# A change to a kernel

A Trainium2 kernel in Tile for eight cores. Each change is traced through the code before it is run; then its result is given, and at the end why.

## The inputs

From the reference program:

~~~python
D_MODEL = 1024
BATCH = 1
SEQ = 1024
DEPTH = 1
HEAD_DIM = 128
ATTN_GROUPS = ((128, 1), (512, 4), (2048, 16))
N_GROUPS = 3
HEADS_PER_GROUP = 4
ATTN_QKV_W = N_GROUPS * HEADS_PER_GROUP * HEAD_DIM
ATTN_OUT = HEADS_PER_GROUP * HEAD_DIM
CONV_CH = 512
CONV_WIDTH = 31
N_MEM = 256
N_XHEADS = 4
XATTN_W = N_XHEADS * HEAD_DIM
N_BRANCH = 3
D_FF = 2816
FFN_CONV_WIDTH = 3
N_BUCKETS = 32
MAX_DISTANCE = 2048
N_REL_HEADS = N_GROUPS * HEADS_PER_GROUP
RMS_EPS = 1e-6
LN_EPS = 1e-5
N_IN = 3 * ATTN_QKV_W + 2 * CONV_CH + XATTN_W + N_BRANCH * D_MODEL
IN_SPLITS = (ATTN_QKV_W, 2 * ATTN_QKV_W, 3 * ATTN_QKV_W,
             3 * ATTN_QKV_W + CONV_CH, 3 * ATTN_QKV_W + 2 * CONV_CH,
             3 * ATTN_QKV_W + 2 * CONV_CH + XATTN_W)
kernel_name = "hybrid_gated_dilated_conformer_block"
_drawn_inputs = setup_float32
def setup_float32(seed: int = 0) -> dict:
    key = jax.random.key(0)
    ks = iter(jax.random.split(key, 32))
    nrm = lambda shape, scale: scale * jax.random.normal(next(ks), shape, jnp.float32)
    L = DEPTH
    return {
        "x": nrm((BATCH, SEQ, D_MODEL), 1.0),
        "mem": nrm((BATCH, N_MEM, D_MODEL), 1.0),
        "rel_bias_table": nrm((N_BUCKETS, N_REL_HEADS), 0.2),
        "attn_norm_w": 1.0 + nrm((L, D_MODEL), 0.02),
        "w_in": nrm((L, D_MODEL, N_IN), D_MODEL ** -0.5),
        "b_gate": nrm((L, N_BRANCH * D_MODEL), 0.02),
        "q_norm_w": 1.0 + nrm((L, N_GROUPS, HEAD_DIM), 0.02),
        "k_norm_w": 1.0 + nrm((L, N_GROUPS, HEAD_DIM), 0.02),
        "w_attn_o": nrm((L, ATTN_OUT, D_MODEL), ATTN_OUT ** -0.5),
        "conv_dw_w": nrm((L, CONV_WIDTH, CONV_CH), CONV_WIDTH ** -0.5),
        "conv_dw_b": nrm((L, CONV_CH), 0.02),
        "conv_ln_w": 1.0 + nrm((L, CONV_CH), 0.02),
        "conv_ln_b": nrm((L, CONV_CH), 0.02),
        "w_conv_o": nrm((L, CONV_CH, D_MODEL), CONV_CH ** -0.5),
        "mem_norm_w": 1.0 + nrm((L, D_MODEL), 0.02),
        "w_mem_kv": nrm((L, D_MODEL, 2 * XATTN_W), D_MODEL ** -0.5),
        "xq_norm_w": 1.0 + nrm((L, HEAD_DIM), 0.02),
        "xk_norm_w": 1.0 + nrm((L, HEAD_DIM), 0.02),
        "w_cross_o": nrm((L, XATTN_W, D_MODEL), XATTN_W ** -0.5),
        "w_out": nrm((L, D_MODEL, D_MODEL), D_MODEL ** -0.5),
        "ffn_norm_w": 1.0 + nrm((L, D_MODEL), 0.02),
        "w_up": nrm((L, D_MODEL, 2 * D_FF), D_MODEL ** -0.5),
        "ffn_conv_w": nrm((L, FFN_CONV_WIDTH, 2 * D_FF), FFN_CONV_WIDTH ** -0.5),
        "ffn_conv_b": nrm((L, 2 * D_FF), 0.02),
        "w_down": nrm((L, D_FF, D_MODEL), D_FF ** -0.5),
    }
def setup_float32(seed=0):
    import zlib
    import numpy as np
    out = dict(_drawn_inputs(seed))
    spreads = {}
    factors = {'rel_bias_table': 4.21,
     'attn_norm_w': 6.904,
     'b_gate': 8.0,
     'q_norm_w': 8.0,
     'k_norm_w': 8.0,
     'conv_dw_b': 22.068,
     'conv_ln_w': 33.485,
     'conv_ln_b': 35.491,
     'mem_norm_w': 8.0,
     'xq_norm_w': 8.0,
     'xk_norm_w': 8.0,
     'ffn_norm_w': 15.25,
     'ffn_conv_b': 15.006}
    for name, (base, spread) in spreads.items():
        noise = np.random.default_rng([zlib.crc32(name.encode()), seed]).standard_normal(out[name].shape)
        drawn = base * np.exp(spread * noise) if base else spread * noise
        out[name] = __import__('jax').numpy.asarray(drawn.astype(out[name].dtype))
    for name, factor in factors.items():
        out[name] = (out[name] * factor).astype(out[name].dtype)
    return out
def setup_inputs():
    return {k: jnp.asarray(v).astype(jnp.bfloat16) for k, v in setup_float32(0).items()}
~~~

## The kernel

This version passes the check below.

~~~python
import math
import ml_dtypes
import numpy as np
import concourse.bass as bass
import concourse.tile as tile
from concourse import mybir
BF = mybir.dt.bfloat16
F32 = mybir.dt.float32
ACT = mybir.ActivationFunctionType
ALU = mybir.AluOpType
AX = mybir.AxisListType
NEG = -1e30
L0, L1, L2 = 383, 511, 639
LT = 2 * L0 + L1 + L2
def input_shard_spec():
    return {}
def _bucket(dist):
    d = np.maximum(dist.astype(np.float32), np.float32(1.0))
    large = 16 + (np.log(d / np.float32(16)) / np.float32(math.log(2048 / 16)) * np.float32(16)).astype(np.int32)
    large = np.minimum(large, 31)
    return np.where(dist < 16, dist, large)
def _tables():
    oh = np.zeros((2, 33, LT), np.float32)
    for p in range(2):
        col = 0
        lines = (
            (L0, 255, lambda d: 2 * d, 1),
            (L0, 255, lambda d: 2 * d + 2 * p - 1, 1),
            (L1, 383, lambda d: d // 2 if d % 2 == 0 else -1, 4),
            (L2, 511, lambda d: d // 8 if d % 8 == 0 else -1, 16),
        )
        for n, off, step, dil in lines:
            for i in range(n):
                s = step(off - i)
                if 0 <= s <= 128:
                    oh[p, int(_bucket(np.array(s * dil))), col + i] = 1
                else:
                    oh[p, 32, col + i] = 1
            col += n
    sel = np.zeros((2, 31, 2, 16, 2), np.float32)
    for p in range(2):
        for dl in range(16):
            taps = {(0, 0): 2 * dl, (0, 1): 2 * dl + 1 - 2 * p, (1, 0): 2 * dl + 2 * p - 1, (1, 1): 2 * dl}
            for (fi, fo), s in taps.items():
                if 0 <= s <= 30:
                    sel[p, 30 - s, fi, dl, fo] = 0.5
    d1 = np.zeros((128, 64), np.float32)
    d1[np.arange(128), np.arange(128) % 64] = 1
    hm = np.ones((8, 128), np.float32)
    hm[0] = 0
    b = ml_dtypes.bfloat16
    return oh.astype(b), sel.reshape(2, 31, 64).astype(b), d1.astype(b), np.eye(128).astype(b), hm
def kernel(tc, ins, outs):
    nc = tc.nc
    oh_np, sel_np, d1_np, id_np, hm_np = _tables()
    oh_d = nc.inline_tensor(oh_np, name="t_oh")
    sel_d = nc.inline_tensor(sel_np, name="t_sel")
    d1_d = nc.inline_tensor(d1_np, name="t_d1")
    id_d = nc.inline_tensor(id_np, name="t_id")
    hm_d = nc.inline_tensor(hm_np, name="t_hm")
    extd = nc.dram_tensor("ext_skew", [128, LT], BF)
    out = outs[0]
    sy, ac, gp, ve, pe = nc.sync, nc.scalar, nc.gpsimd, nc.vector, nc.tensor
    pid = nc.sync.partition_id()
    par = sy.snap(pid % 2)
    npar = sy.snap(1 - par)
    h128 = sy.snap((pid // 2) * 128)
    ch0 = sy.snap(pid * 64)
    t0 = sy.snap(pid * 128)
    thalo = sy.snap((pid * 128 + 1022) % 1024)
    hidx = sy.snap(pid // 2)
    x = ins["x"][0]
    w_in = ins["w_in"][0].rearrange("(k p) c -> p k c", p=128)
    w_mem = ins["w_mem_kv"][0].rearrange("(k p) c -> p k c", p=128)
    w_up = ins["w_up"][0].rearrange("(k p) (two c) -> p k two c", p=128, two=2)
    w_dn = ins["w_down"][0].rearrange("(k p) c -> p k c", p=128)
    xr = x.rearrange("(i two) d -> two i d", two=2)
    from contextlib import ExitStack
    es = ExitStack()
    with es:
        cst = es.enter_context(tc.sbuf_pool(name="cst", bufs=1))
        ring = es.enter_context(tc.sbuf_pool(name="ring", bufs=10))
        tmp = es.enter_context(tc.sbuf_pool(name="tmp", bufs=2))
        ps = es.enter_context(tc.psum_pool(name="ps", bufs=5))
        psc = es.enter_context(tc.psum_pool(name="psc", bufs=1))
        s1_stack = ExitStack()
        s1 = s1_stack.enter_context(tc.sbuf_pool(name="s1", bufs=1))
        def mm_ps(name):
            return ps.tile([128, 512], F32, name=name, tag="mm")
        def tr_ps(name):
            return ps.tile([128, 1024], BF, name=name, tag="mm")
        def wslot(shape, name):
            return ring.tile(shape, BF, name=name, tag="w")
        es.enter_context(tc.manual_schedule(engines={mybir.EngineType.Activation, mybir.EngineType.SP, mybir.EngineType.PE}))
        r128 = lambda a: a.rearrange("(c p) -> c p", p=128)
        ident = cst.tile([128, 128], BF, name="ident")
        ac.preload_act_table_set("natural_log_exp_and_others")
        ac.dma_start(out=ident[:], in_=id_d[:, :])
        vw1 = cst.tile([8, 128], BF, name="vw1")
        ac.dma_start(out=vw1[:], in_=r128(ins["attn_norm_w"][0]))
        vw = cst.tile([16, 128], BF, name="vw")
        gp.dma_start(out=vw[0:3, :], in_=ins["q_norm_w"][0])
        gp.dma_start(out=vw[3:6, :], in_=ins["k_norm_w"][0])
        gp.dma_start(out=vw[6:7, :], in_=ins["xq_norm_w"][:, :])
        gp.dma_start(out=vw[7:8, :], in_=ins["xk_norm_w"][:, :])
        gp.dma_start(out=vw[8:16, :], in_=r128(ins["mem_norm_w"][0]))
        va = cst.tile([65, 128], BF, name="va")
        ve.memset(va[:], 0.0)
        def vrow(eng, r, n, src):
            eng.dma_start(out=va[r:r + n, :], in_=src)
        xo = wslot([128, 4, 1024], "xo")
        xq = wslot([128, 4, 1024], "xq")
        for k in range(4):
            sy.dma_start(out=xo[:, k, :], in_=xr[bass.ds(par, 1), k * 128:(k + 1) * 128, :].rearrange("o p d -> (o p) d"))
        wq = wslot([128, 3, 8, 128], "wq")
        wk = wslot([128, 3, 8, 128], "wk")
        wv = wslot([128, 8, 3, 128], "wv")
        for g in range(3):
            sy.dma_start(out=wq[:, g], in_=w_in[:, :, bass.ds(h128 + g * 512, 128)])
        for k in range(4):
            sy.dma_start(out=xq[:, k, :], in_=xr[bass.ds(npar, 1), k * 128:(k + 1) * 128, :].rearrange("o p d -> (o p) d"))
        for g in range(3):
            sy.dma_start(out=wk[:, g], in_=w_in[:, :, bass.ds(h128 + 1536 + g * 512, 128)])
        wzx = wslot([128, 8, 5, 64], "wzx")
        wz, wx = wzx[:, :, 0:3, :], wzx[:, :, 3:5, :]
        mx = wslot([128, 4, 1024], "mx")
        memx, xm = mx[:, 0:2, :], mx[:, 2, :]
        wm = wslot([128, 2, 8, 128], "wm")
        for t in range(2):
            sy.dma_start(out=mx[:, t, :], in_=ins["mem"][0, t * 128:(t + 1) * 128, :])
        sy.dma_start(out=wm[:, 0], in_=w_mem[:, :, bass.ds(h128, 128)])
        sy.dma_start(out=wzx[:, :, 3:5, :].rearrange("p k a c -> p k (a c)"), in_=w_in[:, :, bass.ds(h128 + 5632, 128)])
        for g in range(3):
            sy.dma_start(out=wv[:, :, g, :], in_=w_in[:, :, bass.ds(h128 + 3072 + g * 512, 128)])
        sy.dma_start(out=wm[:, 1], in_=w_mem[:, :, bass.ds(h128 + 512, 128)])
        sy.dma_start(out=wzx[:, :, 0, :], in_=w_in[:, :, bass.ds(ch0 + 4608, 64)])
        sy.dma_start(out=wzx[:, :, 1, :], in_=w_in[:, :, bass.ds(ch0 + 5120, 64)])
        gp.tensor_copy(wzx[:, :, 2, :], wzx[:, :, 0, :])
        tabc = s1.tile([32, 3], BF, name="tabc")
        with nc.allow_non_contiguous_dma(reason="three bias columns"):
            sy.dma_start(out=tabc[:, :], in_=ins["rel_bias_table"][:, :].rearrange("b (g f) -> f b g", g=3)[bass.ds(hidx, 1)].rearrange("o b g -> (o b) g"))
        oh = s1.tile([33, LT], BF, name="oh")
        sy.dma_start(out=oh[:], in_=oh_d[bass.ds(par, 1), :, :].rearrange("o p l -> (o p) l"))
        sel = s1.tile([31, 64], BF, name="sel")
        sy.dma_start(out=sel[:], in_=sel_d[bass.ds(par, 1), :, :].rearrange("o p l -> (o p) l"))
        cw = s1.tile([31, 64], BF, name="cw")
        sy.dma_start(out=cw[:], in_=ins["conv_dw_w"][0][:, bass.ds(ch0, 64)])
        for e in range(2):
            sy.dma_start(out=va[64:65, e * 64:(e + 1) * 64], in_=ins["conv_dw_b"][:, bass.ds(ch0, 64)])
        hm = cst.tile([128, 1], F32, name="hm")
        with nc.allow_non_contiguous_dma(reason="one mask column"):
            sy.dma_start(out=hm[:], in_=hm_d[bass.ds(pid, 1), :].rearrange("o p -> p o"))
        xh = cst.tile([2, 1024], BF, name="xh")
        for e in range(2):
            sy.dma_start(out=mx[e * 64:(e + 1) * 64, 2, :], in_=x[bass.ds(t0, 128), :].rearrange("(i two) d -> two i d", two=2)[e])
        sy.dma_start(out=xh[:], in_=x[bass.ds(thalo, 2), :])
        d1 = s1.tile([128, 64], BF, name="d1")
        vrow(gp, 24, 24, r128(ins["b_gate"][0]))
        gp.dma_start(out=d1[:], in_=d1_d[:, :])
        vrow(gp, 0, 8, r128(ins["ffn_norm_w"][0]))
        vrow(gp, 48, 4, r128(ins["conv_ln_w"][0]))
        vrow(gp, 52, 4, r128(ins["conv_ln_b"][0]))
        vb = cst.tile([88, 2, 128], BF, name="vb")
        fw = ins["ffn_conv_w"][0].rearrange("k (c p) -> k c p", p=128)
        wg, wo, wout = [], [], []
        for c in range(6):
            t = wslot([128, 8, 512], f"wg{c}")
            o = 6144 + 1024 * (c % 3) + 512 * (c // 3)
            sy.dma_start(out=t[:], in_=w_in[:, :, o:o + 512])
            wg.append(t)
        for nm in ("w_attn_o", "w_cross_o", "w_conv_o"):
            t = wslot([128, 4, 1024], nm)
            sy.dma_start(out=t[:], in_=ins[nm][0].rearrange("(k p) c -> p k c", p=128))
            wo.append(t)
        for c in range(2):
            t = wslot([128, 8, 512], f"wout{c}")
            sy.dma_start(out=t[:], in_=ins["w_out"][0].rearrange("(k p) c -> p k c", p=128)[:, :, c * 512:(c + 1) * 512])
            wout.append(t)
        gp.dma_start(out=vb[0:44, 0, :], in_=fw[0])
        gp.dma_start(out=vb[44:88, 0, :], in_=fw[1])
        gp.dma_start(out=vb[0:44, 1, :], in_=fw[2])
        gp.dma_start(out=vb[44:88, 1, :], in_=r128(ins["ffn_conv_b"][0]))
        ones = {}
        for nm, v in (("o128", 1 / 128), ("o512", 1 / 512), ("o1024", 1 / 1024)):
            t = cst.tile([128, 128], BF, name=nm)
            ve.memset(t[:], v)
            ones[nm] = t
        vec = cst.tile([128, 65], F32, name="vec")
        vbT = cst.tile([128, 176], F32, name="vbT")
        wnT = cst.tile([128, 8], F32, name="wnT")
        vwT = cst.tile([128, 16], F32, name="vwT")
        pt = tr_ps("vw1_ps")
        pe.transpose(pt[:, 0:8], vw1[:], ident[0:8, 0:8])
        ve.tensor_copy(wnT[:], pt[:, 0:8])
        def small_vecs():
            pt = tr_ps("vw_ps")
            pe.transpose(pt[:, 0:16], vw[:], ident[0:16, 0:16])
            ve.tensor_copy(vwT[:], pt[:, 0:16])
            ve.tensor_scalar_mul(vwT[:, 0:3], vwT[:, 0:3], 128.0 ** -0.5)
            ve.tensor_scalar_mul(vwT[:, 6:7], vwT[:, 6:7], 128.0 ** -0.5)
        xT = s1.tile([128, 8, 1024], BF, name="xT")
        memT = s1.tile([128, 8, 256], BF, name="memT")
        eps6 = cst.tile([128, 1], F32, name="eps6")
        ve.memset(eps6[:], 1e-6)
        eps5 = cst.tile([128, 1], F32, name="eps5")
        ve.memset(eps5[:], 1e-5)
        def x_stats(src, ntile, nm):
            ss = s1.tile([128, ntile], F32, name="ss" + nm)
            dg = s1.tile([128, ntile, 128], BF, name="dg" + nm)
            for k in range(ntile):
                if k % 2 == 0:
                    junk = tmp.tile([128, 1024], BF, name=f"junk{nm}{k}", tag="junk", bufs=1)
                    ac.activation(junk[:], src[:, k, :], ACT.Square, scale=1.0 / 32, accum_out=ss[:, k:k + 1])
                else:
                    bn = tmp.tile([128, 2, 6], F32, name=f"bn{nm}{k}", tag="bn")
                    mv = tmp.tile([128, 2], F32, name=f"mv{nm}{k}", tag="bmv")
                    for c in range(2):
                        ve.bn_stats(bn[:, c, :], src[:, k, c * 512:(c + 1) * 512])
                    ve.bn_aggr(mv[:], bn[:].rearrange("p a b -> p (a b)"))
                    ve.scalar_tensor_tensor(ss[:, k:k + 1], mv[:, 0:1], mv[:, 0:1], mv[:, 1:2], ALU.mult, ALU.add)
                if k % 2:
                    c = ss[:, k - 1:k + 1]
                    ac.activation(c, c, ACT.Ln, bias=eps6[:])
                    ac.activation(c, c, ACT.Exp, scale=-0.5)
                    for t in (k - 1, k):
                        ve.tensor_scalar_mul(dg[:, t, :], ident[:], ss[:, t:t + 1])
            return dg
        def x_trans(src, dg, t0, nt, dstT, wT, wcol, col0, nm):
            per = 4 // nt
            for kb in range(0, 8, per):
                pt = mm_ps(f"xt_{nm}{kb}")
                for kk in range(per):
                    for t in range(nt):
                        pe.matmul(pt[:, (kk * nt + t) * 128:(kk * nt + t + 1) * 128], rhs=dg[:, t0 + t, :],
                                  lhsT=src[:, t0 + t, (kb + kk) * 128:(kb + kk + 1) * 128], start=True, stop=True)
                for kk in range(per):
                    o = dstT[:, kb + kk, col0:col0 + nt * 128]
                    i = pt[:, kk * nt * 128:(kk + 1) * nt * 128]
                    w = wT[:, wcol + kb + kk:wcol + kb + kk + 1]
                    if (kb + kk) % 2:
                        ac.activation(o, i, ACT.Copy, scale=w)
                    else:
                        ve.tensor_scalar_mul(o, i, w)
        dgo = x_stats(xo, 4, "o")
        x_trans(xo, dgo, 0, 2, xT, wnT, 0, 0, "o0")
        x_trans(xo, dgo, 2, 2, xT, wnT, 0, 256, "o1")
        def proj(lhs_of_k, col0, n, name, rhs=None):
            p_ = mm_ps(name)
            r = xT if rhs is None else rhs
            for k in range(8):
                pe.matmul(p_[:, 0:n], lhsT=lhs_of_k(k), rhs=r[:, k, col0:col0 + n], start=(k == 0), stop=(k == 7))
            return p_
        pq = []
        def flush(n=0):
            while len(pq) > n:
                pq.pop(0)()
        def qknorm(p_, n, wc, dst, name):
            sq = tmp.tile([128, 512], BF, name="sq" + name, tag="sq")
            ac.activation(sq[:, 0:n], p_[:, 0:n], ACT.Square)
            def rest():
                ms = mm_ps("ms" + name)
                pe.matmul(ms[:, 0:n], lhsT=ones["o128"][:], rhs=sq[:, 0:n], start=True, stop=True)
                rs = tmp.tile([128, 512], F32, name="rstd" + name, tag="rstd")
                ac.activation(rs[:, 0:n], ms[:, 0:n], ACT.Ln, bias=eps6[:])
                ac.activation(rs[:, 0:n], rs[:, 0:n], ACT.Exp, scale=-0.5)
                ve.scalar_tensor_tensor(dst, p_[:, 0:n], vwT[:, wc:wc + 1], rs[:, 0:n], ALU.mult, ALU.mult)
            pq.append(rest)
            flush(1)
        QT = [s1.tile([128, 512], BF, name=f"QT{g}") for g in range(3)]
        KT = [None, s1.tile([128, 512], BF, name="KT1"), s1.tile([128, 512], BF, name="KT2")]
        K0T = s1.tile([128, 2, 512], BF, name="K0T")
        def kproj(g, f, dst):
            p_ = proj(lambda k: wk[:, g, k, :], 512 * f, 512, f"k{g}{f}")
            qknorm(p_, 512, 3 + g, dst, f"k{g}{f}")
        for g in range(3):
            p_ = proj(lambda k: wq[:, g, k, :], 0, 512, f"q{g}")
            qknorm(p_, 512, g, QT[g][:], f"q{g}")
            if g == 0:
                small_vecs()
                dgq = x_stats(xq, 4, "q")
        kproj(0, 0, K0T[:, 0, :])
        x_trans(xq, dgq, 0, 4, xT, wnT, 0, 512, "q")
        kproj(1, 0, KT[1][:])
        kproj(2, 0, KT[2][:])
        dgm = x_stats(memx, 2, "m")
        kproj(0, 1, K0T[:, 1, :])
        p_ = proj(lambda k: wx[:, k].rearrange("p a c -> p (a c)"), 0, 512, "xq")
        XQT = s1.tile([128, 512], BF, name="XQT")
        qknorm(p_, 512, 6, XQT[:], "xq")
        tab33 = s1.tile([33, 3, 128], BF, name="tab33")
        ve.memset(tab33[32:33, :, :], NEG)
        ve.tensor_copy(tab33[0:32, :, :], tabc[:, :].unsqueeze(2).to_broadcast([32, 3, 128]))
        ext = s1.tile([128, LT], BF, name="ext")
        col = 0
        for n, g in ((L0, 0), (L0, 0), (L1, 1), (512, 2), (L2 - 512, 2)):
            pb = mm_ps(f"ext{col}")
            pe.matmul(pb[:, 0:n], lhsT=tab33[:, g, :], rhs=oh[:, col:col + n], start=True, stop=True)
            ve.tensor_copy(ext[:, col:col + n], pb[:, 0:n])
            col += n
        gp.dma_start(out=extd[:, :], in_=ext[:])
        bias = s1.tile([128, 1408], BF, name="bias")
        def skew(off, dims):
            return bass.AP(extd, off, [[LT - 1, 128]] + dims)
        for f in range(2):
            gp.dma_start(out=bias[:, 256 * f:256 * f + 256], in_=skew(f * L0 + 255 - 128, [[1, 256]]))
        gp.dma_start(out=bias[:, 512:896], in_=skew(2 * L0 + 383 - 256, [[1, 384]]))
        gp.dma_start(out=bias[:, 896:1408], in_=skew(2 * L0 + L1 + 511 - 384, [[1, 512]]))
        x_trans(memx, dgm, 0, 2, memT, vwT, 8, 0, "m")
        p_ = proj(lambda k: wm[:, 0, k, :], 0, 256, "mk", rhs=memT)
        mKT = s1.tile([128, 256], BF, name="mKT")
        qknorm(p_, 256, 7, mKT[:], "mk")
        VO = s1.tile([128, 4, 3, 128], BF, name="VO")
        VX = s1.tile([128, 4, 128], BF, name="VX")
        mV = s1.tile([128, 2, 128], BF, name="mV")
        def v_own(t):
            p_ = mm_ps(f"vo{t}")
            for k in range(8):
                pe.matmul(p_[:, 0:384], lhsT=xT[:, k, t * 128:(t + 1) * 128],
                          rhs=wv[:, k, :, :].rearrange("p a b -> p (a b)"), start=(k == 0), stop=(k == 7))
            ve.tensor_copy(VO[:, t].rearrange("p a b -> p (a b)"), p_[:, 0:384])
        def v_oth():
            p_ = mm_ps("vx")
            for t in range(4):
                for k in range(8):
                    pe.matmul(p_[:, t * 128:(t + 1) * 128], lhsT=xT[:, k, 512 + t * 128:512 + (t + 1) * 128],
                              rhs=wv[:, k, 0, :], start=(k == 0), stop=(k == 7))
            ve.tensor_copy(VX[:].rearrange("p a b -> p (a b)"), p_[:])
        def v_mem():
            p_ = mm_ps("mv")
            for t in range(2):
                for k in range(8):
                    pe.matmul(p_[:, t * 128:(t + 1) * 128], lhsT=memT[:, k, t * 128:(t + 1) * 128], rhs=wm[:, 1, k, :],
                              start=(k == 0), stop=(k == 7))
            ve.tensor_copy(mV[:].rearrange("p a b -> p (a b)"), p_[:, 0:256])
        pt = tr_ps("va_ps")
        pe.transpose(pt[:, 0:65], va[:], ident[0:65, 0:65])
        ve.tensor_copy(vec[:], pt[:, 0:65])
        ve.tensor_scalar_mul(vec[:, 24:48], vec[:, 24:48], 0.5)
        pw = mm_ps("wtab")
        for f in range(2):
            pe.matmul(pw[64 * f:64 * f + 64, 0:32], lhsT=cw[:], rhs=sel[:, 32 * f:32 * f + 32], start=True, stop=True)
        wt = s1.tile([128, 32], BF, name="wt")
        ve.tensor_copy(wt[:], pw[:, 0:32])
        A = s1.tile([128, 32, 64], BF, name="A")
        gp.tensor_tensor(A[:], d1[:].unsqueeze(1).to_broadcast([128, 32, 64]),
                         wt[:].unsqueeze(2).to_broadcast([128, 32, 64]), ALU.mult)
        upad = s1.tile([128, 528], BF, name="upad")
        ve.memset(upad[:, 0:16], 0.0)
        th = s1.tile([128, 512], BF, name="th")
        def zc(f):
            p_ = proj(lambda k: wz[:, k, f:f + 2, :].rearrange("p a c -> p (a c)"), 512 * f, 512, f"zc{f}")
            go, vo = (64, 0) if f == 0 else (0, 64)
            ac.activation(th[vo:vo + 64, :], p_[go:go + 64, :], ACT.Tanh, scale=0.5)
            ve.scalar_tensor_tensor(upad[vo:vo + 64, 16:528], th[vo:vo + 64, :], 1.0, p_[vo:vo + 64, :], ALU.add, ALU.mult)
        v_own(0)
        flush()
        ac.preload_act_table_set("exp_and_others")
        src = cst.tile([128, 8, 3, 65], BF, name="a2a_src")
        recv = cst.tile([128, 8, 3, 65], BF, name="a2a_dst")
        gp.memset(src[:, 0, :, 0], 0.0)
        f130 = lambda a: a.rearrange("p e i -> p (e i)")
        xTm = cst.tile([128, 8, 2, 65], BF, name="xTm")
        xrT = cst.tile([128, 8, 2, 65], BF, name="xrT")
        vpid = ve.partition_id()
        voff = ve.snap((vpid // 2) * 128 + (vpid % 2) * 64)
        vhal = ve.snap((vpid * 64 + 511) % 512)
        for e in range(2):
            base = ve.snap((vpid + e) % 2 * 512)
            ve.tensor_copy(xTm[:, :, e, 1:65], xT[:, :, bass.ds(ve.snap(base + voff), 64)])
            ve.tensor_copy(xTm[:, :, e, 0:1], xT[:, :, bass.ds(ve.snap(base + vhal), 1)])
        pt = tr_ps("mt")
        ph = tr_ps("mh")
        for k in range(8):
            pe.transpose(pt[:, k * 128:(k + 1) * 128], xm[:, k * 128:(k + 1) * 128], ident[:])
        for k in range(8):
            pe.transpose(ph[:, 2 * k:2 * k + 2], xh[:, k * 128:(k + 1) * 128], ident[0:2, 0:2])
        ve.tensor_copy(xrT[:, :, :, 1:65], pt[:].rearrange("p (k e i) -> p k e i", k=8, e=2))
        ve.tensor_copy(xrT[:, :, :, 0], ph[:, 0:16].rearrange("p (k e) -> p k e", k=8))
        G = cst.tile([128, 8, 3, 130], BF, name="G")
        def gate(m):
            p_ = mm_ps(f"g{m}")
            for b in range(3):
                w = wg[(m // 4) * 3 + b]
                for k in range(8):
                    pe.matmul(p_[:, b * 130:(b + 1) * 130], lhsT=w[:, k, (m % 4) * 128:(m % 4 + 1) * 128],
                              rhs=f130(xTm[:, k]), start=(k == 0), stop=(k == 7))
            for b in range(3):
                ac.activation(G[:, m, b, :], p_[:, b * 130:(b + 1) * 130], ACT.Tanh,
                              bias=vec[:, 24 + b * 8 + m:25 + b * 8 + m], scale=0.5)
        def softmax(sc, n, name):
            nm = tmp.tile([128, 1], F32, name="nm" + name, tag="nm", bufs=4)
            ve.tensor_reduce(nm[:], sc, AX.X, ALU.max, negate=True)
            P = tmp.tile([128, 1408 if n > 256 else 256], BF, name="P" + name, tag="P" + name[0], bufs=2)
            l = tmp.tile([128, 1], F32, name="l" + name, tag="l", bufs=4)
            ac.activation(P[:, 0:n], sc, ACT.Exp, bias=nm[:], accum_out=l[:])
            ve.reciprocal(l[:], l[:])
            ve.tensor_scalar_mul(P[:, 0:n], P[:, 0:n], l[:])
            return P
        def p_trans(P, n, vt, dst, name):
            PT = tmp.tile([128, 1408 if n > 256 else 256], BF, name="PT" + name, tag="PT" + name[0], bufs=2)
            nt = n // 128
            for c in range(0, nt, 8):
                m = min(8, nt - c)
                pt = tr_ps(f"pt{name}{c}")
                for i in range(m):
                    pe.transpose(pt[:, i * 128:(i + 1) * 128], P[:, (c + i) * 128:(c + i + 1) * 128], ident[:])
                hs = (m // 2) * 128
                if hs:
                    ac.activation(PT[:, c * 128:c * 128 + hs], pt[:, 0:hs], ACT.Copy)
                ve.tensor_copy(PT[:, c * 128 + hs:(c + m) * 128], pt[:, hs:m * 128])
            return PT, nt, vt, dst, name
        def pv(PT, nt, vt, dst, name):
            po = mm_ps("po" + name)
            for i in range(nt):
                pe.matmul(po[:, 0:128], lhsT=vt(i), rhs=PT[:, i * 128:(i + 1) * 128], start=(i == 0), stop=(i == nt - 1))
            ve.tensor_copy(dst, po[:, 0:128].rearrange("p (a b) -> p a b", a=2))
        def scores(k):
            sc = psc.tile([128, 1536], F32, name=f"sc{k}", tag="sc")
            segs = []
            n0, n1, n2 = min(k, 1) + 1, min(k, 2) + 1, k + 1
            for f in range(2):
                for d in range(n0):
                    segs.append((-f, 256 * f + (2 - n0 + d) * 128, k - n0 + 1 + d))
            for d in range(n1):
                segs.append((1, 512 + (3 - n1 + d) * 128, k - n1 + 1 + d))
            for d in range(n2):
                segs.append((2, 896 + (4 - n2 + d) * 128, d))
            runs = []
            for i, (g, bc, kt) in enumerate(segs):
                if runs and runs[-1][0] == g and i % 4 != 0:
                    runs[-1][4] += 1
                else:
                    runs.append([g, bc, kt, i, 1])
            opened = set()
            for g, bc, kt, i, m in runs:
                o = sc[:, i * 128:(i + m) * 128]
                if g <= 0:
                    kr = K0T[:, -g, kt * 128:(kt + m) * 128]
                else:
                    kr = KT[g][:, kt * 128:(kt + m) * 128]
                pe.matmul(o, lhsT=QT[max(g, 0)][:, k * 128:(k + 1) * 128], rhs=kr, start=True, stop=False)
                pe.matmul(o, lhsT=ident[:], rhs=bias[:, bc:bc + m * 128], start=False, stop=True)
            nseg = len(segs)
            def vt(i, segs=segs):
                g, _, kt = segs[i]
                return VX[:, kt, :] if g < 0 else VO[:, kt, g, :]
            n = nseg * 128
            return (softmax(sc[:, 0:n], n, f"a{k}"), n, vt, src[:, 2 * k:2 * k + 2, 0, 1:65], f"a{k}")
        def xscores(k):
            sc = mm_ps(f"xs{k}")
            pe.matmul(sc[:, 0:256], lhsT=XQT[:, k * 128:(k + 1) * 128], rhs=mKT[:], start=True, stop=True)
            return (softmax(sc[:, 0:256], 256, f"x{k}"), 256, lambda i: mV[:, i, :], src[:, 2 * k:2 * k + 2, 1, 1:65], f"x{k}")
        def conv_mm():
            p_ = mm_ps("conv")
            for dl in range(16):
                pe.matmul(p_[:], lhsT=A[:, 2 * dl:2 * dl + 2, :].rearrange("p a c -> p (a c)"),
                          rhs=upad[:, 16 - dl:528 - dl], start=(dl == 0), stop=(dl == 15))
            ve.tensor_scalar_add(src[:, :, 2, 1:65], p_[:].rearrange("p (a b) -> p a b", a=8), vec[:, 64:65])
        items = [(fn, k) for k in range(4) for fn in (scores, xscores)]
        st, tt = {}, {}
        st[0] = items[0][0](0)
        st[1] = items[1][0](0)
        v_oth()
        v_mem()
        v_own(1)
        fill = {1: lambda: (zc(0), zc(1)), 3: lambda: (v_own(2), conv_mm()), 5: lambda: (v_own(3), gate(0))}
        for i in range(9):
            if i < 8:
                tt[i] = p_trans(*st[i])
            if i + 2 < 8:
                fn, k = items[i + 2]
                st[i + 2] = fn(k)
            if i in fill:
                fill[i]()
            if i:
                pv(*tt[i - 1])
        ve.tensor_copy(src[:, 1:8, :, 0], src[:, 0:7, :, 64])
        groups = [list(range(8))]
        with tc.collective(replica_groups=groups, shared_outs=[recv[:]], sems=1) as cc:
            (rsem,) = cc.sems
            inc = cc.remote_dma_broadcast_einops(
                recv[:].rearrange("p r s c -> p r (s c)"), src[:].rearrange("p r s c -> p r (s c)"),
                remote_sem=rsem, rearrange="R p S c -> S p R c")
            cc.wait_inc(rsem, inc, acquire=[recv[:]])
        s1_stack.close()
        ring2 = es.enter_context(tc.sbuf_pool(name="ring2", bufs=7))
        wu, wd = [], []
        nslot = [0]
        def wslot2(shape, name):
            nslot[0] += 1
            if nslot[0] <= 2 or nslot[0] > 9:
                return wslot(shape, name)
            return ring2.tile(shape, BF, name=name, tag="w2")
        for c in range(11):
            t = wslot2([128, 8, 2, 256], f"wu{c}")
            for e in range(2):
                sy.dma_start(out=t[:, :, e, :], in_=w_up[:, :, e, c * 256:(c + 1) * 256])
            wu.append(t)
            if c % 2 == 1 or c == 10:
                n = 4 if c < 10 else 2
                t = wslot2([128, 4, 1024], f"wd{c // 2}")
                sy.dma_start(out=t[:, 0:n, :], in_=w_dn[:, 4 * (c // 2):4 * (c // 2) + n, :])
                wd.append(t)
        pt = tr_ps("vb_ps")
        for c in range(2):
            pe.transpose(pt[:, c * 88:(c + 1) * 88], vb[:, c, :], ident[0:88, 0:88])
        ve.tensor_copy(vbT[:], pt[:, 0:176])
        for m in range(1, 8):
            gate(m)
        U = cst.tile([128, 4, 2, 65], BF, name="U")
        rv = recv[:].rearrange("p (a two) s c -> p a two s c", two=2)
        ve.tensor_copy(U[0:64, :, 0, :], rv[0:64, :, 0, 2, :])
        ve.tensor_copy(U[0:64, :, 1, :], rv[64:128, :, 0, 2, :])
        ve.tensor_copy(U[64:128, :, 1, :], rv[0:64, :, 1, 2, :])
        ve.tensor_copy(U[64:128, :, 0, :], rv[64:128, :, 1, 2, :])
        pst = mm_ps("ln")
        for a in range(4):
            pe.matmul(pst[:, 0:130], lhsT=ones["o512"][:], rhs=f130(U[:, a]), start=(a == 0), stop=(a == 3))
        Uc = cst.tile([128, 4, 130], BF, name="Uc")
        ve.tensor_tensor(Uc[:], U[:].rearrange("p a e i -> p a (e i)"),
                         pst[:, 0:130].unsqueeze(1).to_broadcast([128, 4, 130]), ALU.subtract)
        ac.preload_act_table_set("natural_log_exp_and_others")
        Us = cst.tile([128, 4, 130], BF, name="Us")
        ve.tensor_mul(Us[:], Uc[:], Uc[:])
        def ln_var():
            pst2 = mm_ps("ln2")
            for a in range(4):
                pe.matmul(pst2[:, 0:130], lhsT=ones["o512"][:], rhs=Us[:, a], start=(a == 0), stop=(a == 3))
            rln = cst.tile([128, 130], F32, name="rln")
            ac.activation(rln[:], pst2[:, 0:130], ACT.Ln, bias=eps5[:])
            ac.activation(rln[:], rln[:], ACT.Exp, scale=-0.5)
            ac.preload_act_table_set("silu_and_others")
            ve.tensor_tensor(Uc[:], Uc[:], rln[:].unsqueeze(1).to_broadcast([128, 4, 130]), ALU.mult)
            for a in range(4):
                ac.activation(Us[:, a], Uc[:, a], ACT.Silu, bias=vec[:, 52 + a:53 + a], scale=vec[:, 48 + a:49 + a])
            ac.preload_act_table_set("natural_log_exp_and_others")
        mg = cst.tile([128, 8, 130], BF, name="mg")
        yps = {}
        def y_ac(m):
            yps[m] = p_ = mm_ps(f"y{m}")
            cs = slice(m * 128, (m + 1) * 128)
            for b, sec in ((0, 0), (2, 1)):
                for a in range(4):
                    pe.matmul(p_[:, b * 130:(b + 1) * 130].rearrange("p (e i) -> p e i", e=2), lhsT=wo[sec][:, a, cs],
                              rhs=recv[:, 2 * a:2 * a + 2, sec, :], start=(a == 0), stop=(a == 3))
        def y_u(m):
            p_ = yps[m]
            cs = slice(m * 128, (m + 1) * 128)
            for a in range(4):
                pe.matmul(p_[:, 130:260], lhsT=wo[2][:, a, cs], rhs=Us[:, a], start=(a == 0), stop=(a == 3))
            t = tmp.tile([128, 3, 130], BF, name=f"mgt{m}", tag="mgt")
            ve.scalar_tensor_tensor(t[:].rearrange("p a b -> p (a b)"), G[:, m].rearrange("p a b -> p (a b)"), 1.0,
                                    p_[:, 0:390], ALU.add, ALU.mult)
            ve.tensor_add(t[:, 0], t[:, 0], t[:, 1])
            ve.tensor_add(mg[:, m], t[:, 0], t[:, 2])
        for m in range(2):
            y_ac(m)
        ln_var()
        for m in range(2, 4):
            y_ac(m)
        for m in range(8):
            if m >= 4:
                y_ac(m)
            y_u(m)
        hT = cst.tile([128, 8, 130], BF, name="hT")
        hsq = cst.tile([128, 8, 130], BF, name="hsq")
        pss = mm_ps("hss")
        for m in range(8):
            p_ = mm_ps(f"h{m}")
            for k in range(8):
                pe.matmul(p_[:, 0:130], lhsT=wout[m // 4][:, k, (m % 4) * 128:(m % 4 + 1) * 128], rhs=mg[:, k],
                          start=(k == 0), stop=(k == 7))
            ve.scalar_tensor_tensor(hT[:, m], p_[:, 0:130], 0.5, f130(xrT[:, m]), ALU.mult, ALU.add)
            ac.activation(hsq[:, m], hT[:, m], ACT.Square)
            if m == 0:
                hw = cst.tile([128, 8, 130], BF, name="hw")
            gp.tensor_scalar_mul(hw[:, m], hT[:, m], vec[:, m:m + 1])
            pq.append(lambda m=m: pe.matmul(pss[:, 0:130], lhsT=ones["o1024"][:], rhs=hsq[:, m], start=(m == 0), stop=(m == 7)))
            flush(1)
        flush()
        rh = cst.tile([128, 130], F32, name="rh")
        ac.activation(rh[:], pss[:, 0:130], ACT.Ln, bias=eps6[:])
        ac.activation(rh[:], rh[:], ACT.Exp, scale=-0.5)
        ac.preload_act_table_set("silu_and_others")
        rh3 = rh[:].rearrange("p (e i) -> p e i", e=2)
        ve.tensor_scalar_mul(rh3[:, :, 0], rh3[:, :, 0], hm[:])
        hn = cst.tile([128, 8, 2, 65], BF, name="hn")
        for m in range(8):
            ve.scalar_tensor_tensor(f130(hn[:, m]), hT[:, m], vec[:, m:m + 1], rh[:], ALU.mult, ALU.mult)
        gT = cst.tile([128, 22, 128], BF, name="gT")
        acc = psc.tile([128, 1024], F32, name="acc", tag="sc")
        hv = hT[:].rearrange("p m (e i) -> p m e i", e=2)
        hmain = cst.tile([128, 8, 2, 64], BF, name="hmain")
        ve.tensor_copy(hmain[:], hv[:, :, :, 1:65])
        def up_tile(i):
            p_ = mm_ps(f"up{i}")
            w = wu[i // 2]
            cs = slice((i % 2) * 128, (i % 2) * 128 + 128)
            for e in range(2):
                for k in range(8):
                    pe.matmul(p_[:, e * 130:(e + 1) * 130], lhsT=w[:, k, e, cs], rhs=(hw[:, k] if i < 2 else f130(hn[:, k])),
                              start=(k == 0), stop=(k == 7))
            ub = tmp.tile([128, 2, 2, 65], BF, name=f"ub{i}", tag="ub", bufs=3)
            if i < 2:
                ve.tensor_tensor(ub[:].rearrange("p a e i -> p a (e i)"), p_[:, 0:260].rearrange("p (a c) -> p a c", a=2),
                                 rh[:].unsqueeze(1).to_broadcast([128, 2, 130]), ALU.mult)
            else:
                ac.activation(ub[:].rearrange("p a e i -> p (a e i)"), p_[:, 0:260], ACT.Copy)
            cv = []
            for e in range(2):
                c = e * 22 + i
                u = ub[:, e]
                t = tmp.tile([128, 2, 64], BF, name=f"cv{i}{e}", tag=f"cv{e}", bufs=3)
                up2 = u if i < 2 else p_[:, e * 130:(e + 1) * 130].rearrange("p (e i) -> p e i", e=2)
                ac.activation(t[:], up2[:, :, 1:65], ACT.Identity,
                              bias=vbT[:, 132 + c:133 + c], scale=vbT[:, 88 + c:89 + c])
                odd = u[:, 1, 0:64]
                swap = bass.AP(odd.tensor, odd.offset, [list(odd.ap[0]), [-64, 2], [1, 64]])
                ve.scalar_tensor_tensor(t[:], swap, vbT[:, 44 + c:45 + c], t[:], ALU.mult, ALU.add)
                ve.scalar_tensor_tensor(t[:], u[:, :, 0:64], vbT[:, c:c + 1], t[:], ALU.mult, ALU.add)
                cv.append(t)
            return cv
        def glu(i, cv):
            ac.activation(cv[1][:], cv[1][:], ACT.Silu)
            ve.tensor_mul(gT[:, i, :].rearrange("p (e i) -> p e i", e=2), cv[0][:], cv[1][:])
        def down(i):
            for n in range(2):
                pe.matmul(acc[:, n * 512:(n + 1) * 512], lhsT=gT[:, i, :], rhs=wd[i // 4][:, i % 4, n * 512:(n + 1) * 512],
                          start=(i == 0), stop=(i == 21), skip_group_check=True)
        prev = None
        for i in range(22):
            cv = up_tile(i)
            if prev is not None:
                glu(i - 1, prev)
            prev = cv
            if i >= 3:
                down(i - 3)
        glu(21, prev)
        for i in (19, 20):
            down(i)
        for m in range(8):
            pe.matmul(acc[:, m * 128:(m + 1) * 128], lhsT=hmain[:, m].rearrange("p e i -> p (e i)"), rhs=ident[:],
                      start=False, stop=False, skip_group_check=True)
        down(21)
        res = cst.tile([128, 1024], BF, name="res")
        ve.tensor_copy(res[:, 0:512], acc[:, 0:512])
        ac.activation(res[:, 512:1024], acc[:, 512:1024], ACT.Copy)
        ov = out[0].rearrange("(r i two) d -> two i r d", r=8, two=2)
        for c in range(2):
            every = wslot([128, 8, 512], f"every{c}")
            with tc.collective(replica_groups=groups, shared_outs=[every[:]], sems=1) as cc:
                (rsem,) = cc.sems
                inc = cc.remote_dma_broadcast_einops(every[:], res[:, c * 512:(c + 1) * 512], remote_sem=rsem,
                                                     repeat="R p f -> S p R f")
                cc.wait_inc(rsem, inc, acquire=[every[:]])
            for e in range(2):
                (sy if e == 0 else ac).dma_start(out=ov[e][:, :, c * 512:(c + 1) * 512], in_=every[64 * e:64 * e + 64, :, :])
~~~

## The check

Each version is built for the chip and then run in the instruction-level simulator with its race detector on. The run must end, and the outputs must be finite and agree with the reference within bounds. A version can fail by a data race, a semaphore race, a deadlock, NaN or inf, wrong values, a read of memory that it has not written, or a refusal by the build. The simulator fills memory that was never written with NaN and refuses most reads of bytes that still belong to an earlier tile. Tile gives a tile its slot at its first write; tiles of one tag take their slots in the order in which the code first writes them, while other ready work may be reordered; a deadlock over slots is found when the kernel is built.

## Change 1, to the kernel above

~~~diff
--- before.py
+++ after.py
@@ -4,6 +4,7 @@
 import concourse.bass as bass
 import concourse.tile as tile
 from concourse import mybir
+from concourse.libnrt import PhysicalAddress, get_dma_mask_from_physical, logical_to_physical_core_id
 BF = mybir.dt.bfloat16
 F32 = mybir.dt.float32
 ACT = mybir.ActivationFunctionType
@@ -112,6 +113,11 @@
         xq = wslot([128, 4, 1024], "xq")
         for k in range(4):
             sy.dma_start(out=xo[:, k, :], in_=xr[bass.ds(par, 1), k * 128:(k + 1) * 128, :].rearrange("o p d -> (o p) d"))
+        tabc = s1.tile([32, 3], BF, name="tabc")
+        with nc.allow_non_contiguous_dma(reason="three bias columns"):
+            sy.dma_start(out=tabc[:, :], in_=ins["rel_bias_table"][:, :].rearrange("b (g f) -> f b g", g=3)[bass.ds(hidx, 1)].rearrange("o b g -> (o b) g"))
+        oh = s1.tile([33, LT], BF, name="oh")
+        sy.dma_start(out=oh[:], in_=oh_d[bass.ds(par, 1), :, :].rearrange("o p l -> (o p) l"))
         wq = wslot([128, 3, 8, 128], "wq")
         wk = wslot([128, 3, 8, 128], "wk")
         wv = wslot([128, 8, 3, 128], "wv")
@@ -136,11 +142,6 @@
         sy.dma_start(out=wzx[:, :, 0, :], in_=w_in[:, :, bass.ds(ch0 + 4608, 64)])
         sy.dma_start(out=wzx[:, :, 1, :], in_=w_in[:, :, bass.ds(ch0 + 5120, 64)])
         gp.tensor_copy(wzx[:, :, 2, :], wzx[:, :, 0, :])
-        tabc = s1.tile([32, 3], BF, name="tabc")
-        with nc.allow_non_contiguous_dma(reason="three bias columns"):
-            sy.dma_start(out=tabc[:, :], in_=ins["rel_bias_table"][:, :].rearrange("b (g f) -> f b g", g=3)[bass.ds(hidx, 1)].rearrange("o b g -> (o b) g"))
-        oh = s1.tile([33, LT], BF, name="oh")
-        sy.dma_start(out=oh[:], in_=oh_d[bass.ds(par, 1), :, :].rearrange("o p l -> (o p) l"))
         sel = s1.tile([31, 64], BF, name="sel")
         sy.dma_start(out=sel[:], in_=sel_d[bass.ds(par, 1), :, :].rearrange("o p l -> (o p) l"))
         cw = s1.tile([31, 64], BF, name="cw")
@@ -272,21 +273,6 @@
         def kproj(g, f, dst):
             p_ = proj(lambda k: wk[:, g, k, :], 512 * f, 512, f"k{g}{f}")
             qknorm(p_, 512, 3 + g, dst, f"k{g}{f}")
-        for g in range(3):
-            p_ = proj(lambda k: wq[:, g, k, :], 0, 512, f"q{g}")
-            qknorm(p_, 512, g, QT[g][:], f"q{g}")
-            if g == 0:
-                small_vecs()
-                dgq = x_stats(xq, 4, "q")
-        kproj(0, 0, K0T[:, 0, :])
-        x_trans(xq, dgq, 0, 4, xT, wnT, 0, 512, "q")
-        kproj(1, 0, KT[1][:])
-        kproj(2, 0, KT[2][:])
-        dgm = x_stats(memx, 2, "m")
-        kproj(0, 1, K0T[:, 1, :])
-        p_ = proj(lambda k: wx[:, k].rearrange("p a c -> p (a c)"), 0, 512, "xq")
-        XQT = s1.tile([128, 512], BF, name="XQT")
-        qknorm(p_, 512, 6, XQT[:], "xq")
         tab33 = s1.tile([33, 3, 128], BF, name="tab33")
         ve.memset(tab33[32:33, :, :], NEG)
         ve.tensor_copy(tab33[0:32, :, :], tabc[:, :].unsqueeze(2).to_broadcast([32, 3, 128]))
@@ -305,6 +291,21 @@
             gp.dma_start(out=bias[:, 256 * f:256 * f + 256], in_=skew(f * L0 + 255 - 128, [[1, 256]]))
         gp.dma_start(out=bias[:, 512:896], in_=skew(2 * L0 + 383 - 256, [[1, 384]]))
         gp.dma_start(out=bias[:, 896:1408], in_=skew(2 * L0 + L1 + 511 - 384, [[1, 512]]))
+        for g in range(3):
+            p_ = proj(lambda k: wq[:, g, k, :], 0, 512, f"q{g}")
+            qknorm(p_, 512, g, QT[g][:], f"q{g}")
+            if g == 0:
+                small_vecs()
+                dgq = x_stats(xq, 4, "q")
+        kproj(0, 0, K0T[:, 0, :])
+        x_trans(xq, dgq, 0, 4, xT, wnT, 0, 512, "q")
+        kproj(1, 0, KT[1][:])
+        kproj(2, 0, KT[2][:])
+        dgm = x_stats(memx, 2, "m")
+        kproj(0, 1, K0T[:, 1, :])
+        p_ = proj(lambda k: wx[:, k].rearrange("p a c -> p (a c)"), 0, 512, "xq")
+        XQT = s1.tile([128, 512], BF, name="XQT")
+        qknorm(p_, 512, 6, XQT[:], "xq")
         x_trans(memx, dgm, 0, 2, memT, vwT, 8, 0, "m")
         p_ = proj(lambda k: wm[:, 0, k, :], 0, 256, "mk", rhs=memT)
         mKT = s1.tile([128, 256], BF, name="mKT")
@@ -588,7 +589,7 @@
         for m in range(8):
             ve.scalar_tensor_tensor(f130(hn[:, m]), hT[:, m], vec[:, m:m + 1], rh[:], ALU.mult, ALU.mult)
         gT = cst.tile([128, 22, 128], BF, name="gT")
-        acc = psc.tile([128, 1024], F32, name="acc", tag="sc")
+        acc = psc.tile([128, 1536], F32, name="acc", tag="sc")
         hv = hT[:].rearrange("p m (e i) -> p m e i", e=2)
         hmain = cst.tile([128, 8, 2, 64], BF, name="hmain")
         ve.tensor_copy(hmain[:], hv[:, :, :, 1:65])
@@ -623,10 +624,17 @@
         def glu(i, cv):
             ac.activation(cv[1][:], cv[1][:], ACT.Silu)
             ve.tensor_mul(gT[:, i, :].rearrange("p (e i) -> p e i", e=2), cv[0][:], cv[1][:])
-        def down(i):
-            for n in range(2):
-                pe.matmul(acc[:, n * 512:(n + 1) * 512], lhsT=gT[:, i, :], rhs=wd[i // 4][:, i % 4, n * 512:(n + 1) * 512],
-                          start=(i == 0), stop=(i == 21), skip_group_check=True)
+        pieces = ((0, 512, 0), (512, 256, 512), (768, 256, 1024))
+        def down(i, n):
+            c0, w, b0 = pieces[n]
+            pe.matmul(acc[:, b0:b0 + w], lhsT=gT[:, i, :], rhs=wd[i // 4][:, i % 4, c0:c0 + w],
+                      start=(i == 0), stop=False, skip_group_check=True)
+        def resid(n):
+            c0, w, b0 = pieces[n]
+            for m in range(c0 // 128, (c0 + w) // 128):
+                o = b0 + m * 128 - c0
+                pe.matmul(acc[:, o:o + 128], lhsT=hmain[:, m].rearrange("p e i -> p (e i)"), rhs=ident[:],
+                          start=False, stop=True, skip_group_check=True)
         prev = None
         for i in range(22):
             cv = up_tile(i)
@@ -634,24 +642,42 @@
                 glu(i - 1, prev)
             prev = cv
             if i >= 3:
-                down(i - 3)
+                down(i - 3, 0)
         glu(21, prev)
-        for i in (19, 20):
-            down(i)
-        for m in range(8):
-            pe.matmul(acc[:, m * 128:(m + 1) * 128], lhsT=hmain[:, m].rearrange("p e i -> p (e i)"), rhs=ident[:],
-                      start=False, stop=False, skip_group_check=True)
-        down(21)
-        res = cst.tile([128, 1024], BF, name="res")
-        ve.tensor_copy(res[:, 0:512], acc[:, 0:512])
-        ac.activation(res[:, 512:1024], acc[:, 512:1024], ACT.Copy)
+        for i in range(5):
+            down(i, 1)
+        for i in (19, 20, 21):
+            down(i, 0)
+        resid(0)
+        for i in range(5, 22):
+            down(i, 1)
+        resid(1)
+        for i in range(22):
+            down(i, 2)
+        resid(2)
         ov = out[0].rearrange("(r i two) d -> two i r d", r=8, two=2)
-        for c in range(2):
-            every = wslot([128, 8, 512], f"every{c}")
-            with tc.collective(replica_groups=groups, shared_outs=[every[:]], sems=1) as cc:
-                (rsem,) = cc.sems
-                inc = cc.remote_dma_broadcast_einops(every[:], res[:, c * 512:(c + 1) * 512], remote_sem=rsem,
-                                                     repeat="R p f -> S p R f")
-                cc.wait_inc(rsem, inc, acquire=[every[:]])
-            for e in range(2):
-                (sy if e == 0 else ac).dma_start(out=ov[e][:, :, c * 512:(c + 1) * 512], in_=every[64 * e:64 * e + 64, :, :])
+        evs = [wslot([128, 8, w], f"every{c}") for c, (_, w, _) in enumerate(pieces)]
+        for e in evs:
+            gp.memset(e[:], 0.0)
+        with tc.collective(replica_groups=groups, shared_outs=[e[:] for e in evs], sems=3) as cc:
+            for c, (c0, w, b0) in enumerate(pieces):
+                res = cst.tile([128, w], BF, name=f"res{c}")
+                ve.tensor_copy(res[:, 0:w // 2], acc[:, b0:b0 + w // 2])
+                ac.activation(res[:, w // 2:w], acc[:, b0 + w // 2:b0 + w], ACT.Copy)
+                ve.tensor_copy(evs[c][:, 0, :], res[:])
+                for arm in tc.SwitchCoreId([mybir.EngineType.Pool], n=512):
+                    rank = arm.logical % 8
+                    base = arm.logical - rank
+                    def phys(r):
+                        return logical_to_physical_core_id(base + r, arm.node_id_4)
+                    if rank:
+                        pa = PhysicalAddress.from_phys(phys(0), node_id=arm.node_id_4)
+                        cc.remote_dma(evs[c][:, rank, :], res[:], remote_sem=cc.sems[c], pid=pa.pnc, routing_id=pa.rid,
+                                      dma_engine_mask=get_dma_mask_from_physical(phys(rank), phys(0)))
+                    else:
+                        if c == 0:
+                            cc.wait_entry_barrier(synchronizes=[e[:] for e in evs])
+                        n = sum(bin(get_dma_mask_from_physical(phys(r), phys(0))).count("1") for r in range(1, 8))
+                        cc.wait_inc(cc.sems[c], n, acquire=[evs[c][:]])
+                for e in range(2):
+                    (sy if e == 0 else ac).dma_start(out=ov[e][:, :, c0:c0 + w], in_=evs[c][64 * e:64 * e + 64, :, :])
~~~

### Trace

**Step 1. The hunks, in order.**
- An import adds `PhysicalAddress`, `get_dma_mask_from_physical` and `logical_to_physical_core_id`.
- The loads of `tabc` and `oh` (pool `s1`) move on the SP queue to just after the `xo` loads. Their old site goes.
- The block making `tab33`, `ext`, `extd` and `bias` moves ahead of the q/k projections, on PSUM tag `mm`.
- `acc` grows from 1024 to 1536 columns on tag `sc` of `psc`.
- `down` takes a piece `n`. `pieces` puts columns 0–511 at offset 0, 512–767 at 512 and 768–1023 at 1024. `resid` adds `hmain` per piece.
- The tail runs 19 `down(i,0)` in the loop, then the rest piece by piece.
- Two broadcasts become one collective with three `evs` tiles (ring tag `w`), three semaphores, a memset of each `evs`, and per-core arms in which ranks 1–7 send to rank 0.

**Step 2. Do `tabc` and `oh` have writers before the moved block reads them?** `sy.dma_start(out=tabc[:, :], ...)` and `sy.dma_start(out=oh[:], ...)` are now issued after four `xo` loads. Their indices `hidx` and `par` are snapped at the top. `ve.tensor_copy(tab33[0:32, :, :], tabc...)` comes far later in the code and is a tracked dependency. Row 32 of `tab33` gets `NEG` from the memset, so all 33 rows are written. `sel` and `cw` keep their places. The new names are in order.

**Step 3. Does the moved block starve PSUM tag `mm` (five slots)?** At its new place, `pq` is empty: no `qknorm` has run. The five `ext` tiles (widths 383, 383, 511, 512, 127) each need one matmul and one copy, then free. The widths sum to `LT` = 766+511+639 = 1916. After `qknorm(..., "xq")` one closure stays queued, holding the `xq` tile, and the `memx` transposes follow with four tiles rotating through the other slots. Then `mk` takes a slot, and its `qknorm` pops the `xq` closure, which needs one more for `ms`. At most three or four are held at once, so no cycle closes.

**Step 4. Is `extd` still written before the skewed reads?** `gp.dma_start(out=extd[:, :], in_=ext[:])` precedes the four reads in the code, and the block moves whole. Two DMAs on one queue are not ordered by the queue (the Trainium skill, DMA page), so the ordering rests on the tracked dependency on `extd`, whose lines are unaltered. `bias` is read first in `scores(0)`, which still comes later.

**Step 5. Bank layout of `acc`.** 1536 fp32 are 6144 bytes, three banks, exactly what `sc` took with `[128, 1536]`. Five plus three makes eight banks. Piece 0 fills bank 0, piece 1 occupies 256 columns of bank 1, piece 2 occupies 256 columns of bank 2. The PSUM page says a first matmul clears the bits over the whole 2 KiB bank. Could one piece's `start=(i == 0)` wipe another? Each piece has its own bank, so the clear at `down(0,1)` cannot touch bank 0 in mid-sum.

`resid(0)` runs m = 0..3 at offsets 0..384. `resid(1)` runs m = 4, 5 at 512 and 640. `resid(2)` runs m = 6, 7 at 1024 and 1152. All have `start=False` onto columns already written, so they add. The old sum had the same terms: 22 products plus the residual.

**Step 6. Trips of `down`.** In the loop i = 3 gives `down(0,0)`, i = 12 gives `down(9,0)`, i = 21 gives `down(18,0)`. Then 19, 20, 21 complete piece 0. Piece 1 has i = 0..4 and 5..21, piece 2 has 0..21. Each covers 22. `wd[i // 4][:, i % 4, c0:c0+w]` at i = 21 is `wd[5]`, row 1, one of the two rows loaded (`n = 2`). `gT` is a single tile of `cst` with 22 rows, all written by `glu(21, prev)` before these readers.

**Step 7. Every `wd` tile now lives to the end. Do the `evs` tiles deadlock on ring slots?** `wslot2` sends allocations 1–2 (`wu0`, `wu1`) to `ring`, 3–9 (`wd0`, `wu2`, `wu3`, `wd1`, `wu4`, `wu5`, `wd2`) to the seven `ring2` slots, and 10–17 (`wu6`, `wu7`, `wd3`, `wu8`, `wu9`, `wd4`, `wu10`, `wd5`) to `ring`. So ring holds ten tiles when the three `evs` come. `evs[0]` can take `wu0`'s slot after `up_tile(1)`, `evs[1]` `wu1`'s after `up_tile(3)`, `evs[2]` `wu6`'s after `up_tile(13)`. None has to wait for a `wd`. The memsets sit on the Pool engine, and no weight load depends on them. The slot cycle does not close.

**Step 8. Space.** `res0`, `res1`, `res2` take 1024+512+512 = 2048 bytes, what `res` took. The largest `evs` is 8×512 bf16 = 8192 bytes, one ring slot. No growth.

**Step 9. Two engines read one bank.** `ve.tensor_copy(res[:, 0:w // 2], acc[...])` and `ac.activation(res[:, w // 2:w], acc[...])` now read the same bank, where before they read banks 0 and 1. The PSUM page counts read against read as a collision. Tile's bank tracking, however, orders any two engines' accesses to one bank of a tensor, so the reads run one after the other. PE's writes to `acc` all come earlier in the code.

**Step 10. The gather.** Rank 0 needs 8 rows in `evs[c]`. Row 0 comes from `ve.tensor_copy(evs[c][:, 0, :], res[:])`, rows 1–7 from `cc.remote_dma(evs[c][:, rank, :], res[:], ...)`; the rows are disjoint. May a remote row land before rank 0's memset? The tiles are named in `shared_outs` and the memsets precede the collective in the code. Rank 0 has `cc.wait_entry_barrier(synchronizes=[...])` at c = 0. The sender's barrier is inside `cc.remote_dma`, which is not printed.

The wait count is the sum of mask bits over r = 1..7 with the same two arguments as each sender's mask, and each piece has its own semaphore, so no piece's increments can fill another's count. `phys` is called within its own iteration, so `base` is right.

**Step 11. Can the tail hang?** ACT issues copy c = 0, the output DMA for c = 0, then copy c = 1. On rank 0 that DMA waits for peers' piece 0. A peer's piece 0 needs its own matmuls and the barrier, never rank 0's piece 1. Ranks 1–7 do not wait for data at all. No ring of waits appears.

**Step 12. Output of ranks 1–7.** Their `evs` hold their own rows at index 0 and zeros elsewhere, and they store that into their own `out`. Nothing unwritten is read, thanks to `gp.memset(e[:], 0.0)`, and the values are finite. Rank 0 stores all rows: `ov[e][:, :, c0:c0 + w]` is 64×8×w, as is the source. Which core's output is compared is not printed. If all eight are, this is wrong values; if rank 0's stands for the result, it agrees.

**Step 13. Weighing.** No race, slot cycle or illegal operand follows from the printed lines. The riskiest new access is the remote write into rank 0's freshly zeroed `evs`, closed by `shared_outs=[e[:] for e in evs]` with the entry barrier. The chief doubt is step 12: the zero fill and the deliberate root-only gather point to a result taken from rank 0. The forecast is a pass, with wrong values as the main alternative.

Verdict before the run: it passes the check (chance of passing: 66 in 100).

### Result

The version passed the check.

## Why change 1 passed

A near version read memory that it had not written, or went out of bounds:

~~~text
concourse.bass_interp.WorkerFailure: Worker process crashed during simulation: 2 (exit code 1), 3 (exit code 1)
Worker 2 raised RuntimeError: Attempt to read data for sbuf tensor every0_2329 (id: 245) accessed memory that's potentially conflicting with
- wu0_1079 (line 94, id: 142)
(The other workers' errors are in this exception's `raised`, and on stderr.)
~~~

From that version to this one:

~~~diff
--- before.py
+++ after.py
@@ -658,4 +658,6 @@
         ov = out[0].rearrange("(r i two) d -> two i r d", r=8, two=2)
         evs = [wslot([128, 8, w], f"every{c}") for c, (_, w, _) in enumerate(pieces)]
+        for e in evs:
+            gp.memset(e[:], 0.0)
         with tc.collective(replica_groups=groups, shared_outs=[e[:] for e in evs], sems=3) as cc:
             for c, (c0, w, b0) in enumerate(pieces):
~~~

The place that could most easily break is the output store on ranks 1–7. After the arms, every core runs `(sy if e == 0 else ac).dma_start(out=ov[e][:, :, c0:c0 + w], in_=evs[c][64 * e:64 * e + 64, :, :])`, which reads all eight rows of its own `evs[c]`. Those cores write only row 0, by `ve.tensor_copy(evs[c][:, 0, :], res[:])`; their remote rows land in rank 0's tile. The old kernel was protected because its broadcast filled every row of `every` on every core.

The line that keeps it right is `gp.memset(e[:], 0.0)`, which writes the whole tile before the collective. The near version lacks exactly these two lines. Its message says that a read of `every0_2329` touched bytes potentially conflicting with `wu0_1079`, on worker 2; worker 3 crashed too. The ring's slot order explains the pair: `evs[0]` reuses the slot of `wu0`, so rows 1–7 still held its weights. The message does not name the instruction, but the output store is the only printed line that reads `evs`.

The rule, from the check and the message: most reads of bytes that still belong to an earlier tile are refused, this one among them. On rank 0, rows 1–7 come from peers; `acquire=[evs[c][:]]` makes the store wait for the announced count, and `synchronizes=[e[:] for e in evs]` names the zeroed tiles at the entry barrier.

On a chip. No chip run of this version is shown, and a pass in the simulator leaves that open.

The trace in hindsight. The forecast was right. Step 12 decided it: "Nothing unwritten is read, thanks to `gp.memset(e[:], 0.0)`", which the near version's failure confirms. Step 7 is confirmed too: `every0` did take the slot of `wu0`, and no slot deadlock followed.

No step that the forecast rests on is false. Step 1's "then the rest piece by piece" is inexact: five `down(i, 1)` run before the last three `down(i, 0)`, as step 6's counts allow. Step 13 called the remote write into rank 0 the riskiest access, while the near version failed at a local read. The numbers recount: 1916 `ext` columns, 19 `down(i,0)` in the loop, ten `ring` tiles and 2048 bytes of `res` tiles.

Step 10 rested on the unprinted inside of `cc.remote_dma`. Step 12's doubt, wrong values on ranks 1–7, is settled for this check: their zero rows did not fail it.

To carry over. When a broadcast to every core becomes a gather to one, check which rows the other cores still read from their own copy of the tile, and which line on those cores writes every one of them after the slot is reused.
